# A change to a kernel

A Trainium2 kernel in raw Bass. Each change is traced through the code before it is run; then its result is given, and at the end why.

## The inputs

From the reference program:

~~~python
D_MODEL = 1024
BATCH = 1
SEQ = 256
DEPTH = 4
N_MIXERS = 3
EXPAND = 2
D_INNER = EXPAND * D_MODEL
CONF_KERNEL = 31
SHORT_KERNEL = 3
FOX_HEADS = 16
FOX_HEAD_DIM = D_INNER // FOX_HEADS
Q_BLOCK = 128
NORM_EPS = 1e-6
N_A = (DEPTH + 2) // 3
N_B = (DEPTH + 1) // 3
N_C = DEPTH // 3
DEPTH_2 = 1
HEAD_DIM = 64
REL_BUCKETS = 32
REL_MAX_DIST = 2048
A_HEADS = 8
A_IDX_HEADS = 4
A_IDX_DIM = 64
A_TOPK_MAX = 256
B_HEADS = 8
B_KV_HEADS = 2
B_GROUP = B_HEADS // B_KV_HEADS
B_CMP_LEN = 32
B_CMP_STRIDE = 16
B_SEL_LEN = 64
B_SEL_TOPK_MAX = 16
B_WINDOW = 512
B_Q_BLOCK = 64
C_GROUPS = ((128, 1), (512, 4), (2048, 16))
C_HEADS_PER_GROUP = 4
C_HEADS = C_HEADS_PER_GROUP * len(C_GROUPS)
C_PAD = 2048
REL_HEADS = A_HEADS + B_HEADS + C_HEADS
D_FF = ((8 * D_MODEL + 3 * 256 - 1) // (3 * 256)) * 256
IN_TOTAL = sum(IN_SIZES)
_gather_rows = jax.vmap(lambda a, i: a[i])
_drawn_inputs = setup_inputs
def setup_inputs(seed=0):
    out = dict(first_inputs(seed))
    for name, value in second_inputs(seed + 1).items():
        if name != "x":
            out[name + "_2"] = value
    return out
def setup_inputs(seed=0):
    import zlib
    import numpy as np
    out = dict(_drawn_inputs(seed))
    spreads = {}
    factors = {'a_conv_b': 3.17,
     'a_ln_b': 5.69,
     'b_q_norm': 3.242,
     'b_k_norm': 3.532,
     'qk_norm_g_2': 2.785}
    for name, (base, spread) in spreads.items():
        noise = np.random.default_rng([zlib.crc32(name.encode()), seed]).standard_normal(out[name].shape)
        drawn = base * np.exp(spread * noise) if base else spread * noise
        out[name] = jnp.asarray(drawn.astype(out[name].dtype))
    for name, factor in factors.items():
        out[name] = (out[name] * factor).astype(out[name].dtype)
    return out
~~~

## The kernel

This version passes the check below. Parts that the changes do not touch are left out, as marked.

~~~python
from contextlib import ExitStack
import numpy as np
import concourse.bass as bass
from concourse import mybir
F32 = mybir.dt.float32
F32R = mybir.dt.float32r
ALU = mybir.AluOpType
ACT = mybir.ActivationFunctionType
AX = mybir.AxisListType.X
P = 128
S = 256
TB = S // P
D = 1024
KD = D // P
# ... lines 15 to 20 left out
TAPS_POOL = TAPS - TAPS_DVE
# ... lines 22 to 61 left out
    for tb in range(TB):
# ... lines 63 to 78 left out
def program(nc, t, out):
    ctx = ExitStack()
    with ctx:
        place = [(nc.sbuf_base + 31) // 32 * 32]
        def sb(name, cols, rows=P, dt=F32):
# ... lines 84 to 88 left out
        def sem(name):
            return ctx.enter_context(nc.semaphore(name))
        cst = sb("cst", C_END)
        ident = cst[:, C_ID:C_ID + P]
        ones = cst[:, C_ONE:C_ONE + P]
        blk64 = cst[:, C_B64:C_B64 + P]
        xT = sb("xT", KD * S)[:, :].rearrange("p (k t) -> p k t", t=S)
        sqb = sb("sqb", KD * S)[:, :].rearrange("p (k t) -> p k t", t=S)
# ... lines 97 to 99 left out
        std = sb("std", 2 * S)
        rr = sb("rr", 2 * S)
# ... lines 102 to 119 left out
        m_hl = over("m_hl", at_vb, 2 * KD)
        std_r = over("std_r", at_std, 2).rearrange("p k t -> p (k t)")
        def mixt(i):
            if i < 8:
                return sqb[:, i:i + 2, :]
# ... lines 125 to 131 left out
        small = sb("small", 256)
        s_r = over("s_r", place[0], 18).rearrange("p k t -> p (k t)")
        scratch = sb("scratch", 4608)
        qk_flat = qk[:, :, :, :].rearrange("p g a t -> p (g a t)")
        rows = qk_flat[:, 0:11 * P].rearrange("p (r c) -> p r c", c=P)
# ... lines 137 to 142 stand in the diff
        accp = scratch[:, 1924:1924 + 4 * S].rearrange("p (r a w) -> p r a w", a=2, w=S)
        sg = scratch[:, 2948:2948 + 2 * S].rearrange("p (r w) -> p r w", w=S)
        sq4 = scratch[:, 3460:3460 + 4 * S].rearrange("p (r w) -> p r w", w=S)
        Lb = scratch[:, 0:6 * 384].rearrange("p (r w) -> p r w", w=384)
        PT = scratch[:, 2304:2304 + 6 * 384].rearrange("p (r w) -> p r w", w=384)
        bank = [ctx.enter_context(nc.psum_tensor(f"bank{i}", [P, 512], F32)) for i in range(8)]
# ... lines 149 to 153 left out
        def norm_g(i, k):
            return cols[:, 8 * i + k:8 * i + k + 1]
# ... lines 156 to 158 left out
        eps = small[:, 0:1]
        gq = small[:, 1:6]
        fb = small[0:FH, 8:9]
        gate_s = small[:, 16:16 + TB * 24].rearrange("p (b n) -> p b n", b=TB)
        mstat = small[:, 64:64 + 18].rearrange("p (r n) -> p r n", r=3)
        nstat = small[:, 84:84 + 18].rearrange("p (r n) -> p r n", r=3)
        sstat = small[:, 104:104 + 18].rearrange("p (r n) -> p r n", r=3)
# ... lines 166 to 171 stand in the diff
        unit_loaded = [sem(f"unit_loaded{i}") for i in range(RING)]
        half_done = sem("half_done")
        hi_done = sem("hi_done")
        lo_dve = sem("lo_dve")
        lo_pool = sem("lo_pool")
        y_raw = sem("y_raw")
        y_hid = sem("y_hid")
        y_split = sem("y_split")
# ... lines 180 to 185 stand in the diff
        set_dve = sem("set_dve")
        tab_done = sem("tab_done")
        tab_copied = sem("tab_copied")
# ... lines 189 to 191 left out
        x_done = sem("x_done")
        sq_done = sem("sq_done")
        ss_done = sem("ss_done")
        std_done = sem("std_done")
        rr_done = sem("rr_done")
# ... lines 197 to 295 left out
        def lo_to(eng, engine, at, mine, done, h_last):
            while at[0] <= min(h_last, len(halves) - 1):
                h = at[0]
                u, src, k, n, dve = halves[h]
                if is_split(h) and dve == mine:
                    eng.wait_ge(hi_done, n_hi[h])
                    engine.tensor_tensor(piece(wlo, h)[:, :, 0:n], src, piece(whi, h)[:, :, 0:n].bitcast(F32),
                                         ALU.subtract).then_inc(done, 1)
# ... lines 304 to 316 left out
        NPH = 6
# ... lines 318 to 424 left out
        GAIN = [0, 2, 3, 1, 4, 5]
        rms_bank = [bank[7 if ph in (0, 2) else 3 if ph == 1 else 2] for ph in range(NPH)]
        def rms_square(act, ph, g):
            act.wait_ge(x_done, 4 * ph + g + 1)
            nc.scalar.activation(sqb[:, 2 * g:2 * g + 2, :], xT[:, 2 * g:2 * g + 2, :], ACT.Square).then_inc(sq_done, 1)
        sq_folded = sem("sq_folded")
        def rms_fold(dve, ph, i):
            dve.wait_ge(sq_done, 4 * ph + i + 2)
            wait(dve, sq_folded, 2 * ph - 1 if i else 0)
            nc.vector.tensor_tensor(sqb[:, 0:2, :], sqb[:, 0:2, :], sqb[:, 2 * i + 2:2 * i + 4, :], ALU.add).then_inc(sq_folded, 1)
# ... lines 435 to 438 left out
        def raw_high(act, ph, g):
            act.wait_ge(x_done, 4 * ph + g + 1)
            for k in (2 * g, 2 * g + 1):
                nc.scalar.activation(xh[:, k, :], xT[:, k, :], ACT.Identity, scale=norm_g(GAIN[ph], k)).then_inc(rh_done, 1)
        def raw_low(dve, ph, g):
            for k in (2 * g, 2 * g + 1):
                dve.wait_ge(rh_done, KD * RAW.index(ph) + k + 1)
                nc.vector.scalar_tensor_tensor(xl[:, k, :], xT[:, k, :], norm_g(GAIN[ph], k), xh[:, k, :].bitcast(F32),
                                               ALU.mult, ALU.subtract).then_inc(rl_done, 1)
# ... lines 448 to 465 stand in the diff
                nc.scalar.activation(gq[:, i:i + 1], cols[:, src:src + 1], ACT.Copy, scale=scale).then_inc(gq_done, 1)
        TABLES = ((0, 16), (16, 4), (20, 4), (24, 4))
# ... lines 468 to 471 left out
        def early_rows(pe):
            pe.wait_ge(early_rows_loaded, 16 * 7)
            nc.tensor.transpose(bank[5][:, 0:96], rows[0:96, 1, :], ident[0:96, 0:96]).then_inc(set_done, 1)
            for i in range(4):
                mm = nc.tensor.transpose(bank[6][:, 124 * i:124 * i + 124], rows[0:124, 3 + i, :], ident[0:124, 0:124])
            mm.then_inc(set_done, 1)
# ... lines 478 to 483 stand in the diff
                mm = nc.tensor.transpose(bank[3][:, 124 * i:124 * i + 124], rows[0:124, 7 + i, :], ident[0:124, 0:124])
            mm.then_inc(set_done, 1)
        def tables(pe, vs):
# ... lines 487 to 491 left out
                pe.wait_ge(tab_copied, 2)
            for v in vs:
# ... lines 494 to 517 stand in the diff
            act.wait_ge(ss_done, ph + 1)
            nc.scalar.activation(std[:, 0:S], rms_bank[ph][:, 0:S], ACT.Sqrt, scale=1.0 / D, bias=eps).then_inc(std_done, 1)
        def norm_high(act, ph, g, u):
            act.wait_ge(xr_done, KD * ph + 2 * g + 2)
            if ph == 1:
                act.wait_ge(half_done, u + 2 * g + 2)
            elif g < 3:
# ... lines 525 to 527 left out
            nc.scalar.copy(xh[:, 2 * g:2 * g + 2, :], sqb[:, 2 * g:2 * g + 2, :]).then_inc(xh_done, 1)
        def norm_low(dve, ph, g):
            dve.wait_ge(xh_done, 4 * RESPLIT.index(ph) + g + 1)
# ... lines 531 to 540 stand in the diff
        def rms_dve(dve, ph):
            dve.wait_ge(std_done, ph + 1)
            nc.vector.reciprocal(rr[:, 0:S], std[:, 0:S]).then_inc(rr_done, 1)
            dve.wait_ge(rr_done, ph + 1)
        def norm_dve_all(dve, ph, ks=range(KD)):
            for k in ks:
                nc.vector.scalar_tensor_tensor(sqb[:, k, :], xT[:, k, :], norm_g(GAIN[ph], k), rr[:, 0:S],
                                               ALU.mult, ALU.mult).then_inc(xr_done, 1)
        def raw_scale(dve, ph, i, g, u, to):
            group_done(dve, u)
            nc.vector.tensor_tensor(to.rearrange("p (a t) -> p a t", t=S), bank[g % 2][:, :].rearrange("p (a t) -> p a t", t=S),
                                    rr_both(), ALU.mult).then_inc(raw_ev, 1)
        def raw_wait(eng, ph, i):
            eng.wait_ge(raw_ev, RAW_EV[ph] + i + 1)
        def proj_raw(pe, g, u, ph, opens=False, ends=False):
            b = f_bank if g is None else take_bank(pe, g)
            for a, h in enumerate(hs(u)):
# ... lines 558 to 560 left out
                for k in range(KD):
                    if opens and a == 0:
                        pe.wait_ge(rl_done, KD * RAW.index(ph) + k + 1)
                    nc.tensor.matmul(o, wh[:, k, :], xh[:, k, :], start=(k == 0), stop=False)
                    nc.tensor.matmul(o, wh[:, k, :], xl[:, k, :], start=False, stop=False)
                    mm = nc.tensor.matmul(o, wl[:, k, :], xh[:, k, :], start=False, stop=(k == KD - 1))
                    if ends and h == last(u) and k in (1, 3, 5):
                        mm.then_inc(raw_used, 1)
                    if opens and a == 0 and k == KD - 3:
                        rms_pe(pe, ph)
                mm.then_inc(half_done, 1)
        def products(out, pairs):
            n = len(pairs)
            for i, ((lh, ll), (rh, rl)) in enumerate(pairs):
                nc.tensor.matmul(out, lh, rh, start=(i == 0), stop=False)
# ... lines 576 to 582 stand in the diff
                if is_split(h):
                    split_ready(pe, h)
                    wh, wl = piece(whi, h), piece(wlo, h)
                else:
                    landed(pe, u)
                for k in range(KD):
                    if first and a == 0 and is_split(h):
                        pe.wait_ge(xn_done, 4 * RESPLIT.index(ph) + k // 2 + 1)
                    elif first and a == 0:
                        pe.wait_ge(xr_done, KD * ph + k + 1)
                    if not is_split(h):
                        mm = nc.tensor.matmul(o, halves[h][1][:, k, :], sqb[:, k, :], start=(k == 0), stop=(k == KD - 1))
                        continue
                    nc.tensor.matmul(o, wh[:, k, :], xh[:, k, :], start=(k == 0), stop=False)
# ... lines 597 to 602 stand in the diff
            w = units[u][0]
            for tb in range(TB):
                for k in range(KD):
                    mm = nc.tensor.matmul(b[:, tb * S:tb * S + w], sqb[:, k, tb * P:(tb + 1) * P], raw(u, KD)[:, k, :],
                                          start=(k == 0), stop=(k == KD - 1))
# ... lines 608 to 613 left out
        def out_unit(pe, n, i, hi, lo, nk, ready, base):
            kb, g, u = n["out"][i]
            b = out_bank(n, g)
            if i == 0 and n.get("by_k"):
                for k in range(KD):
# ... lines 619 to 629 left out
            for a, h in enumerate(hs(u)):
# ... lines 631 to 633 left out
                for k in range(KD):
# ... lines 635 to 637 left out
                    first, end = kk == 0 and a == 0, kk == nk - 1
# ... lines 639 to 676 left out
        def out_dve(dve, n):
            end = n["out"][-1][0]
            for kb, g, u in n["out"]:
                if kb < end or g < 3:
                    dve_ahead(dve, u)
                if kb == end:
# ... lines 683 to 687 left out
                    nc.vector.tensor_tensor(xT[:, 2 * g:2 * g + 2, :], out_bank(n, g)[:, :].rearrange("p (a t) -> p a t", t=S),
                                            xT[:, 2 * g:2 * g + 2, :], ALU.add).then_inc(x_done, 1)
# ... lines 690 to 696 left out
        def out_dve_ffn(dve, n):
            for i, (g, us) in enumerate(n["out"]):
                dve_ahead(dve, us[-1])
                group_done(dve, us[-1])
                nc.vector.tensor_tensor(xT[:, 2 * i:2 * i + 2, :], bank[g % 2][:, :].rearrange("p (a t) -> p a t", t=S),
                                        xT[:, 2 * i:2 * i + 2, :], ALU.add).then_inc(x_done, 1)
# ... lines 703 to 722 left out
            nc.scalar.activation(zb[:, 2 * i:2 * i + 2, :], z_bank(n, i)[:, :].rearrange("p (a t) -> p a t", t=S),
                                 ACT.Silu).then_inc(sz_done, 1)
# ... lines 725 to 731 stand in the diff
                if c % 4 == 0 and c:
                    conf_z(act, n, c // 4 - 1)
                g, u = n["vg"][c]
# ... lines 735 to 747 left out
            def square(c):
                act.wait_ge(conv_done, j * KE + c + 1)
                wait(act, sqm_done, j * KE + c - 3)
                nc.scalar.activation(sq4[:, c % 4, :], yb[:, c, :], ACT.Square).then_inc(sqd_done, 1)
            sigmoid(0)
            for c in range(KE):
                act.wait_ge(u_done, j * KE + c + 1)
                for i in range(TAPS_POOL):
# ... lines 756 to 766 left out
                    bias = cols[:, ROWB + j * KE + c:ROWB + j * KE + c + 1] if i == 0 else 0.0
                    nc.scalar.activation(tmp[:, m % 4, :], src, ACT.Identity, scale=taps[:, j, k, c:c + 1],
                                         bias=bias).then_inc(tmp_done, 1)
                if j == 0 and c == 4:
                    write_skew(act)
                if c == 2:
                    act.wait_ge(m0_done, j + 1)
                    nc.scalar.activation(shift, bank[6][:, 0:S], ACT.Copy, scale=-1.0 / P).then_inc(shift_done, 1)
# ... lines 775 to 778 left out
            nc.scalar.activation(std[:, 0:S], std[:, 0:S], ACT.Sqrt, bias=eps).then_inc(lstd_done, 1)
            for c in range(KE + 2):
# ... lines 781 to 793 left out
                nc.scalar.activation(yb[:, c, :], yb[:, c, :], ACT.Silu, scale=lg, bias=lb).then_inc(act_done, 1)
# ... lines 795 to 800 left out
        def conf_pool(pool, n):
            j = n["j"]
            lo_pool_to(pool, last(n["vg"][0][1]))
            for c in range(KE):
                first = (j * KE + c) * TAPS_POOL
                for i in range(2, TAPS_POOL):
# ... lines 807 to 809 left out
                    pool.wait_ge(tmp_done, first + i + 1)
# ... lines 811 to 815 left out
                    if i >= 4:
                        pool.wait_ge(tap_done, first + (1 if i == 4 else 4 if i == 5 else i - 1))
                    a = tmp[:, (first + i - 2) % 4, :] if i < 4 else to
                    nc.gpsimd.tensor_tensor(to, a, tmp[:, (first + i) % 4, :], ALU.add)\
                        .then_inc(tap_done, 3 if i == 3 else 1)
                pool.wait_ge(tap_done, first + TAPS_POOL)
                nc.gpsimd.tensor_tensor(accp[:, c % 2, 0, :], accp[:, c % 2, 0, :], accp[:, c % 2, 1, :], ALU.add).then_inc(pool_sum, 1)
            for c in range(KE):
# ... lines 824 to 829 left out
                nc.gpsimd.tensor_tensor(y_slot(pool, n["y0"] + c), yb[:, c, :], zb[:, c, :], ALU.mult).then_inc(y_raw, 1)
            lo_pool_to(pool, last(n["out"][-1][2]))
        def conf_dve(dve, n):
            j = n["j"]
            for r in range(3):
# ... lines 835 to 841 stand in the diff
                g, u = n["vg"][0]
                raw_scale(dve, n["ph"], 0, g, u, bank[g % 2][:, :])
            def gated(c):
                g, u = n["vg"][c]
# ... lines 846 to 848 left out
                nc.vector.tensor_tensor(up[:, c % 3, TAPS - 1:UPW], bank[g % 2][:, 0:S], sg[:, c % 2, :],
                                        ALU.mult).then_inc(u_done, 1)
            def join(c):
                done = raw_done if c < 3 else conv_done
                dve.wait_ge(pool_sum, j * KE + c + 1)
                chain(dve, nc.vector.tensor_tensor(yb[:, c, :], acc[c % 2][:, 0, :], accp[:, c % 2, 0, :], ALU.add))
                nc.vector.tensor_tensor(yb[:, c, :], acc[c % 2][:, 1, :], yb[:, c, :], ALU.add).then_inc(done, 1)
                dve.wait_ge(done, 3 * j + c + 1 if c < 3 else j * KE + c + 1)
            gated(0)
            dve.wait_ge(rows_copied, 3)
            for c in range(KE + 1):
# ... lines 860 to 882 left out
                if c == 2:
                    dve.wait_ge(shift_done, j + 1)
                    for i in range(2):
                        dve.wait_ge(raw_done, 3 * j + i + 1)
                        nc.vector.tensor_tensor(yb[:, i, :], yb[:, i, :], shift, ALU.add).then_inc(conv_done, 1)
                if c == 3:
                    dve.wait_ge(raw_done, 3 * j + 3)
                    nc.vector.tensor_tensor(yb[:, 2, :], yb[:, 2, :], shift, ALU.add).then_inc(conv_done, 1)
# ... lines 891 to 895 left out
            nc.vector.scalar_tensor_tensor(std[:, 0:S], bank[6][:, 0:S], 1.0 / E, std[:, 0:S], ALU.mult, ALU.subtract).then_inc(var_done, 1)
            chain(dve, nc.vector.tensor_scalar(negm, bank[7][:, 0:S], -1.0 / E, None, ALU.mult))
            def centre(c):
                nc.vector.tensor_tensor(yb[:, c, :], yb[:, c, :], negm, ALU.add).then_inc(dc_done, 1)
# ... lines 900 to 902 left out
            chain(dve, nc.vector.reciprocal(rstd, std[:, 0:S]))
            for c in range(KE + 3):
# ... lines 905 to 910 left out
                if c < KE:
                    dve.wait_ge(dc_done, j * KE + c + 1)
                    nc.vector.tensor_tensor(yb[:, c, :], yb[:, c, :], rstd, ALU.mult).then_inc(dn_done, 1)
                if c >= 3:
                    y_low(dve, n["y0"] + c - 3, y_hi[:, c - 3, :], y_lo[:, c - 3, :])
            out_dve(dve, n)
# ... lines 917 to 924 stand in the diff
                if c == KE - 1:
                    mm.then_inc(mean_done, 1)
            def squares_of(c):
                pe.wait_ge(sqd_done, j * KE + c + 1)
                nc.tensor.matmul(bank[6][:, 0:S], ones, sq4[:, c % 4, :], start=(c == 0), stop=(c == KE - 1)).then_inc(sqm_done, 1)
            for c in range(KE):
# ... lines 931 to 942 stand in the diff
                    nc.tensor.matmul(bank[6][:, 0:S], ones, yb[:, 0, :], start=True, stop=True).then_inc(m0_done, 1)
                if c % 4 == 3:
# ... lines 945 to 947 left out
                    proj_T(pe, *n["z"][i], at=z_bank(n, i))
# ... lines 949 to 954 left out
            proj_T(pe, *n["z"][4])
# ... lines 956 to 1007 left out
        def scores_dve(dve, A, j):
            job = A.jobs[j]
            r = j % 3
            for i, part in enumerate(job["parts"]):
# ... lines 1012 to 1017 left out
                for tb, (c0, c1) in enumerate(spans(part)):
                    bias = Lb[:, p % 6, c0:c1] if "lay" in part else part["bias"](tb)
# ... lines 1020 to 1022 left out
            dve.wait_ge(A.ttr_done, 2 * A.first[j + 1])
# ... lines 1024 to 1029 left out
            nc.vector.tensor_scalar(d, m, -1.0, 1e29, ALU.mult, ALU.min).then_inc(A.nm_done, 1)
        def exps_act(act, A, j):
# ... lines 1032 to 1034 left out
            for i, part in enumerate(job["parts"]):
                p = A.first[j] + i
                for tb, (c0, c1) in enumerate(spans(part)):
                    nm = nstat[:, r, tb:tb + 1] if job.get("joint") else nstat[:, r, 3 * tb + i:3 * tb + i + 1]
                    nc.scalar.activation(Lb[:, p % 6, c0:c1], Lb[:, p % 6, c0:c1], ACT.Exp, bias=nm, scale=1.0,
                                         accum_out=sstat[:, r, 3 * tb + i:3 * tb + i + 1]).then_inc(A.exp_done, 1)
        def norm_dve(dve, A, j):
# ... lines 1042 to 1044 left out
            dve.wait_ge(A.exp_done, 2 * A.first[j + 1])
# ... lines 1046 to 1136 left out
        def fox_act(act, n):
# ... lines 1138 to 1140 left out
            def gates_log(act):
                raw_wait(act, n["ph"], 0)
                nc.scalar.activation(fw[:, 0, :], fw[:, 1, :], ACT.Identity, bias=fb).then_inc(f_e, 1)
# ... lines 1144 to 1146 left out
                nc.scalar.activation(fw[:, 1, :], fw[:, 1, :], ACT.Exp, scale=-1.0).then_inc(f_e, 1)
                act.wait_ge(f_e, 3)
                nc.scalar.activation(fw[:, 1, :], fw[:, 1, :], ACT.Ln, bias=1.0).then_inc(f_e, 1)
            def root(stage):
                act.wait_ge(f_ss, 8 * stage + 8)
                nc.scalar.activation(ssr, bank[7][0:FH, :], ACT.Sqrt, scale=1.0 / FD, bias=eps[0:FH, :]).then_inc(f_std, 1)
            def high(stage):
                act.wait_ge(f_rr, stage + 1)
                nc.scalar.copy(rr_hl[stage][0:FH, :], rr[0:FH, :]).then_inc(f_hi, 1)
            for G in range(4):
                for i, u in enumerate(n["qk"][G]):
# ... lines 1158 to 1167 left out
                    if (G, i) == (1, 1):
                        act.wait_ge(f_ct, 1)
                        nc.scalar.copy(c_cols, bank[6][:, 0:TB * FH]).then_inc(f_cols, 1)
# ... lines 1171 to 1179 left out
                for b in range(4):
# ... lines 1181 to 1183 left out
                    nc.scalar.activation(fsq[b].rearrange("p (r t) -> p r t", t=S), qk[:, h:h + 2, G % 2, :], ACT.Square).then_inc(f_sq, 1)
# ... lines 1185 to 1214 left out
        def fox_dve(dve, n):
# ... lines 1216 to 1218 left out
            nc.vector.tensor_tensor(fw[:, 1, :], f_bank[0:FH, 0:S], rr[0:FH, 0:S], ALU.mult).then_inc(raw_ev, 1)
            norm_dve_all(dve, n["ph"], (0, 1))
            nc.vector.tensor_scalar(rr_hl[0], cst[0:c_rows, 0:2 * S], 0.0, None, ALU.mult).then_inc(f_c, 1)
            nc.vector.tensor_scalar(rr_hl[1], cst[0:c_rows, 0:2 * S], 0.0, None, ALU.mult).then_inc(f_c, 1)
            nc.vector.tensor_tensor(c_sel, ident[0:c_rows, 0:FH], ident[0:c_rows, 32:32 + FH], ALU.add).then_inc(f_c, 1)
            def scale(s):
# ... lines 1225 to 1227 left out
                for r in range(2):
                    at = qk[:, 2 * m + r, a, :]
                    nc.vector.scalar_tensor_tensor(at, at, gain, rb_bank(s)[:, r * S:(r + 1) * S], ALU.mult, ALU.mult).then_inc(f_n, 1)
            def inverse(stage):
                dve.wait_ge(f_std, stage + 1)
                nc.vector.reciprocal(rr[0:FH, :], ssr).then_inc(f_rr, 1)
# ... lines 1234 to 1714 left out
        def mixers_dve(dve, n):
            rms_dve(dve, n["ph"])
            lo_dve_to(dve, last(n["in"][1][2]))
            for i in range(4):
# ... lines 1719 to 1730 left out
                nc.vector.tensor_tensor(qk[:, SLOTS[i][0], :, :], bank[g % 2][:, :].rearrange("p (a t) -> p a t", t=S),
                                        rr_both(), ALU.mult).then_inc(m_ev, 1)
# ... lines 1733 to 1748 left out
            for m in range(8):
# ... lines 1750 to 1755 left out
                if h == 0:
                    nc.vector.tensor_scalar(at, rel4[:, m % 4, 0:w], vflat[:, tb, V_IW:V_IW + 1], None, ALU.mult).then_inc(i_a, 1)
                else:
                    nc.vector.scalar_tensor_tensor(at, rel4[:, m % 4, 0:w], vflat[:, tb, V_IW + h:V_IW + h + 1], at,
                                                   ALU.mult, ALU.add).then_inc(i_a, 1)
            dve.wait_ge(i_a, 8)
            for tb in range(TB):
                at = isc[:, 0:P] if tb == 0 else isc[:, P:3 * P]
                mk = cst[:, C_MASK + P:C_MASK + S] if tb == 0 else cst[:, C_MASK:C_MASK + S]
                nc.vector.tensor_tensor(at, at, mk, ALU.add).then_inc(i_a, 1)
            dve.wait_ge(i_a, 10)
            done = [0, 0]
            cnt = 0
            for r in range(TOPK // 8):
                for tb in range(TB):
                    at = isc[:, 0:P] if tb == 0 else isc[:, P:3 * P]
                    wait(dve, i_top, done[tb])
# ... lines 1773 to 1775 left out
                for tb in range(TB):
                    at = isc[:, 0:P] if tb == 0 else isc[:, P:3 * P]
                    wait(dve, i_top, done[tb])
# ... lines 1779 to 1782 left out
            for tb in range(TB):
                at = slice(0, P) if tb == 0 else slice(P, 3 * P)
                nc.vector.tensor_scalar(amask[:, at], isc[:, at], -2.0e38, NEG, ALU.is_gt, ALU.mult).then_inc(i_m, 1)
            nc.vector.tensor_copy(ident_r, ident).then_inc(i_m, 1)
            dve.wait_ge(m_std, 1)
            nc.vector.reciprocal(rr[0:32, :], std[0:32, :]).then_inc(m_rr, 1)
# ... lines 1789 to 1791 left out
            nc.vector.scalar_tensor_tensor(kcT, kraw, cols[:, QK2 + 3:QK2 + 4], kstd, ALU.mult, ALU.mult).then_inc(k_fin, 1)
            dve.wait_ge(m_hi, 3)
            nc.vector.tensor_tensor(mrr_lo, rr[0:32, :], mrr_hi.bitcast(F32), ALU.subtract).then_inc(m_lo, 1)
            gain = {0: cols[:, QK2 + 1:QK2 + 2], AQ: gq[:, 1:2], BQ: gq[:, 2:3], KS: cols[:, QK2 + 3:QK2 + 4],
                    CQ: gq[:, 3:4], CK: cols[:, QK2 + 5:QK2 + 6]}
            def scale(m, q, b):
# ... lines 1798 to 1802 left out
                nc.vector.scalar_tensor_tensor(flat, flat, gcol, b[:, 0:wd], ALU.mult, ALU.mult).then_inc(m_n, 1)
# ... lines 1804 to 1813 left out
            for j in range(NJ + 2):
# ... lines 1815 to 1823 left out
                if j >= 2 and jobs[j - 2]["half"] == 1:
                    tile = jobs[j - 2]["tile"]
                    dve.wait_ge(AM.pv_done, AM.first[j - 1])
# ... lines 1827 to 1829 left out
            for p, (h, _, _, _) in enumerate(n["br"]):
# ... lines 1831 to 1834 left out
                nc.vector.tensor_tensor(gt, gt, br_bank(p)[:, :].rearrange("p (a t) -> p a t", t=S), ALU.mult).then_inc(br_used, 1)
                dve.wait_ge(br_used, p + 1)
                if 4 <= p < 8:
                    nc.vector.tensor_tensor(gt, gt, mixt(2 * (p - 4)), ALU.add).then_inc(br_sum, 1)
                if p >= 8:
                    dve.wait_ge(br_sum, p - 7)
                    nc.vector.tensor_tensor(gt, gt, mixt(2 * (p - 4)), ALU.add).then_inc(mixed, 1)
# ... lines 1842 to 1851 left out
        def mixers_pe(pe, n):
# ... lines 1853 to 1868 left out
            for i, (kind, g, u) in enumerate(n["in"]):
                if i < 4:
                    proj_raw(pe, g, u, n["ph"], i == 0, i == 3)
                elif kind == "nat":
                    if i == 4:
                        pe.wait_ge(xr_done, KD * n["ph"] + KD)
# ... lines 1875 to 1905 left out
                if i == 9:
# ... lines 1907 to 1909 left out
                    for g2 in range(B_G):
                        nc.tensor.transpose(bank[5][0:NCMP, 64 + 64 * g2:128 + 64 * g2], vcT[0:64, g2 * NCMP:(g2 + 1) * NCMP],
                                            ident[0:64, 0:64]).then_inc(k_mm, 1)
# ... lines 1913 to 1973 left out
        def ffn_dve(dve, n):
            rms_dve(dve, n["ph"])
            for i, (g, u) in enumerate(n["gu"]):
# ... lines 1977 to 1987 left out
                nc.vector.tensor_tensor(y_slot(dve, n["y0"] + i), src[:, S:2 * S], sg[:, i % 2, :], ALU.mult).then_inc(y_raw, 1)
# ... lines 1989 to 1999 left out
        row_src = [("a_norm", 0, 0, 16), ("b_norm", 0, 16, 8), ("c_norm", 0, 24, 8), ("norm1_g_2", 0, 32, 8), ("norm2_g_2", 0, 40, 8)]
        block = ctx.enter_context(nc.Block())
        @block.sync
        def _(sp):
            def load(dst, src, done):
                sp.dma_start(dst, src).then_inc(done, 16)
# ... lines 2006 to 2009 left out
            def early_load():
                for i, name in enumerate(("a_conv_b", "a_ln_g", "a_ln_b")):
                    load(rows[32 * i:32 * i + 32, 1, :], t[name].rearrange("a (k p) -> (a k) p", p=P), early_rows_loaded)
                for i in range(4):
                    taps_load(i, early_rows_loaded)
            def late_load():
                for name, r, r0, nr in row_src[1:]:
                    load(rows[r0:r0 + nr, r, :], t[name].rearrange("a (k p) -> (a k) p", p=P), late_rows_loaded)
                load(rows[48:49, 0, :], t["b_q_norm"], late_rows_loaded)
                load(rows[49:50, 0, :], t["b_k_norm"], late_rows_loaded)
                for i in range(2):
                    load(rows[50:56, 0, i * HD:(i + 1) * HD], t["qk_norm_g_2"][0], late_rows_loaded)
                load(rows[56:88, 0, :], t["nsa_cmp_pos_2"][0].rearrange("w (l q) d -> (w l) (q d)", q=2), late_rows_loaded)
                load(rows[0:48, 2, :], t["c_conv_w"][0].rearrange("a (k p) -> (a k) p", p=P), late_rows_loaded)
                for i in range(4, 8):
                    taps_load(i, late_rows_loaded)
                load(hot, t["hot"], table_loaded)
                load(small[0:32, 224:224 + HEADS2], t["rel_bias_2"], table_loaded)
                load(cst[:, 2 * P:C_END], t["cst"][:, 2 * P:C_END], rest_loaded)
                load(fb, t["b_f_bias"].rearrange("a h -> h a"), rest_loaded)
# ... lines 2030 to 2037 stand in the diff
                    if is_split(h):
                        sp.wait_ge(hi_done, n_hi[h])
# ... lines 2040 to 2050 left out
        def _(pool):
            nc.gpsimd.memset(eps, EPS).then_inc(set_pool, 1)
            pool.wait_ge(set_pool, 1)
            nc.gpsimd.memset(small[32:33, 224:224 + HEADS2], 1.0).then_inc(set_pool, 1)
            pool.wait_ge(set_pool, 2)
            conf_pool(pool, conf0)
            lo_pool_to(pool, last(short["out"][-1][2]))
            conf_pool(pool, conf1)
# ... lines 2059 to 2074 stand in the diff
            conf_pe(pe, conf1)
            mixers_pe(pe, mixers)
            ffn_pe(pe, ffn)
            for i in range(4):
                pe.wait_ge(x_done, 4 * NPH + i + 1)
                for a in range(2):
                    for tb in range(TB):
                        k = 2 * i + a
                        mm = nc.tensor.transpose(bank[2 + i][:, a * S + tb * P:a * S + (tb + 1) * P], xT[:, k, tb * P:(tb + 1) * P], ident)
# ... lines 2084 to 2092 stand in the diff
            conf_dve(dve, conf1)
# ... lines 2094 to 2106 stand in the diff
            short_act(act, short)
            conf_act(act, conf1)
            mixers_act(act, mixers)
            ffn_act(act, ffn)
            ov = out[0].rearrange("(b p) d -> p b d", p=P)
            for i in range(4):
                act.wait_ge(set_dve, 2 * i + 2)
                act.dma_start(ov[:, :, 2 * i * P:(2 * i + 2) * P], xnat[:, :, 2 * i * P:(2 * i + 2) * P]).then_inc(out_stored, 16)
# ... lines 2115 to 2135 left out
~~~

## The check

Each version is built for the chip and then run in the instruction-level simulator with its race detector on. The run must end, and the outputs must be finite and agree with the reference within bounds. A version can fail by a data race, a semaphore race, a deadlock, NaN or inf, wrong values, a read of memory that it has not written, or a refusal by the build. The simulator fills memory that was never written with NaN and refuses most reads of bytes that still belong to an earlier tile.

## Change 1, to the kernel above

~~~diff
--- before.py
+++ after.py
@@ -137,6 +137,7 @@
         hot = qk_flat[0:33, 11 * P:11 * P + 4 * TABLE]
         tabs = qk_flat[0:16, 11 * P + 4 * TABLE:11 * P + 8 * TABLE].rearrange("p (v j) -> p v j", j=TABLE)
         xnat = yb[:, 0:8, :].rearrange("p k t -> p (k t)").rearrange("p (b d) -> p b d", b=TB)
+        xs = qk_flat[:, 4480:4480 + TB * D].rearrange("p (b d) -> p b d", b=TB)
         UPW = TAPS - 1 + S
         up = scratch[:, 0:3 * UPW].rearrange("p (r w) -> p r w", w=UPW)
         tmp = scratch[:, 900:900 + 4 * S].rearrange("p (r w) -> p r w", w=S)
@@ -166,6 +167,8 @@
         fstat = small[:, 124:124 + 18].rearrange("p (r n) -> p r n", r=3)
         jstat = small[:, 144:144 + 12].rearrange("p (r n) -> p r n", r=3)
         best = small[:, 160:160 + 2 * 8].rearrange("p (r n) -> p r n", r=2)
+        x_part = small[:, 208:212].rearrange("p (i b) -> p i b", b=TB)
+        x_total, x_std, x_rstd, x_warm = small[:, 212:214], small[:, 214:216], small[:, 216:218], small[:, 218:219]
         ident_loaded, gain_loaded, x_loaded = sem("ident_loaded"), sem("gain_loaded"), [sem(f"x_loaded{i}") for i in range(2)]
         early_rows_loaded, late_rows_loaded = sem("early_rows_loaded"), sem("late_rows_loaded")
         table_loaded, rest_loaded = sem("table_loaded"), sem("rest_loaded")
@@ -180,6 +183,7 @@
         xr_done = sem("xr_done")
         xh_done = sem("xh_done")
         set_done = sem("set_done")
+        gain_tr, xs_done, xs_tr, raw_tr = sem("gain_tr"), [sem("xs_by_act"), sem("xs_by_dve")], sem("xs_tr"), sem("raw_tr")
         rows_copied = sem("rows_copied")
         gq_done = sem("gq_done")
         set_pool = sem("set_pool")
@@ -448,18 +452,18 @@
         def rr_both():
             return rr[:, 0:S].unsqueeze(1).to_broadcast((P, 2, S))
         def gain_copy(act):
-            act.wait_ge(set_done, 5)
+            act.wait_ge(gain_tr, 1)
             nc.scalar.copy(cols[:, 0:16], bank[4][:, 0:16]).then_inc(rows_copied, 1)
         def early_rows_copy(act):
-            act.wait_ge(set_done, 6)
+            act.wait_ge(set_done, 1)
             nc.scalar.copy(cols[:, 88:184], bank[5][:, 0:96]).then_inc(rows_copied, 1)
-            act.wait_ge(set_done, 7)
+            act.wait_ge(set_done, 2)
             nc.scalar.copy(convw[:, 0:496], bank[6][:, 0:496]).then_inc(rows_copied, 1)
         def late_rows_copy(act):
-            act.wait_ge(set_done, 8)
+            act.wait_ge(set_done, 3)
             nc.scalar.copy(cols[:, 16:88], bank[6][:, 16:88])
             nc.scalar.copy(cols[:, 184:232], bank[6][:, 184:232]).then_inc(rows_copied, 1)
-            act.wait_ge(set_done, 9)
+            act.wait_ge(set_done, 4)
             nc.scalar.copy(convw[:, 496:992], bank[3][:, 0:496]).then_inc(rows_copied, 1)
             act.wait_ge(rows_copied, 4)
             for i, (src, scale) in enumerate(((FQ, FD ** -0.5), (QK2, HD ** -0.5), (QK2 + 2, HD ** -0.5), (QK2 + 4, HD ** -0.5))):
@@ -478,6 +482,7 @@
         def late_rows(pe):
             pe.wait_ge(late_rows_loaded, 16 * 14)
             pe.wait_ge(rows_copied, 3)
+            pe.wait_ge(x_done, 4)
             nc.tensor.transpose(bank[6][:, 0:88], rows[0:88, 0, :], ident[0:88, 0:88])
             nc.tensor.transpose(bank[6][:, 184:232], rows[0:48, 2, :], ident[0:48, 0:48]).then_inc(set_done, 1)
             for i in range(4):
@@ -494,24 +499,65 @@
                 h0, nh = TABLES[v]
                 nc.tensor.matmul(bank[(2, 7)[v % 2]][0:nh, 0:TABLE], small[0:33, 224 + h0:224 + h0 + nh],
                                  hot[:, v * TABLE:(v + 1) * TABLE], start=True, stop=True).then_inc(tab_done, 1)
-        def full_norm_act(act, ph):
-            for g in range(0 if ph == 0 else 3, 4):
-                rms_square(act, ph, g)
-            if ph == 0:
-                gain_copy(act)
-            act.wait_ge(ss_done, ph + 1)
-            nc.scalar.activation(std[:, 0:S], rms_bank[ph][:, 0:S], ACT.Sqrt, scale=1.0 / D, bias=eps).then_inc(std_done, 1)
-            if ph == 0:
-                early_rows_copy(act)
-        def full_norm_dve(dve, ph):
-            dve.wait_ge(std_done, ph + 1)
-            nc.vector.reciprocal(rr[:, 0:S], std[:, 0:S]).then_inc(rr_done, 1)
-            dve.wait_ge(rr_done, ph + 1)
-            if ph == 0:
-                dve.wait_ge(rows_copied, 1)
+        def halves_of(i):
+            return slice(i * D // 2, (i + 1) * D // 2)
+        def first_norm_act(act):
+            nc.scalar.activation(x_warm, eps, ACT.Sqrt)
+            for i in range(2):
+                act.wait_ge(x_loaded[i], 16)
+                nc.scalar.activation(sqb[:, 2 * i:2 * i + 2, :].rearrange("p k t -> p (k t)"), xnat[:, 0, halves_of(i)], ACT.Square,
+                                     accum_out=x_part[:, i, 0:1]).then_inc(sq_done, 1)
+                if i == 0:
+                    gain_copy(act)
+            act.wait_ge(ss_done, 1)
+            nc.scalar.activation(x_std, x_total, ACT.Sqrt, scale=1.0 / D, bias=eps).then_inc(std_done, 1)
+            act.wait_ge(rr_done, 1)
+            for i in range(2):
+                nc.scalar.activation(xs[:, 0, halves_of(i)], xnat[:, 0, halves_of(i)], ACT.Identity, scale=x_rstd[:, 0:1]).then_inc(xs_done[0], 1)
+            early_rows_copy(act)
+        def first_norm_dve(dve):
+            for i in range(2):
+                dve.wait_ge(x_loaded[i], 16)
+                at = xnat[:, 1, halves_of(i)]
+                nc.vector.scalar_tensor_tensor(sqb[:, 4 + 2 * i:6 + 2 * i, :].rearrange("p k t -> p (k t)"), at, 1.0, at, ALU.mult, ALU.mult,
+                                               accum_out=x_part[:, i, 1:2]).then_inc(sq_done, 1)
+            dve.wait_ge(sq_done, 4)
+            nc.vector.tensor_tensor(x_total, x_part[:, 0, :], x_part[:, 1, :], ALU.add).then_inc(ss_done, 1)
+            dve.wait_ge(std_done, 1)
+            nc.vector.reciprocal(x_rstd, x_std).then_inc(rr_done, 1)
+            dve.wait_ge(rr_done, 1)
+            for i in range(2):
+                nc.vector.tensor_scalar(xs[:, 1, halves_of(i)], xnat[:, 1, halves_of(i)], x_rstd[:, 1:2], None, ALU.mult).then_inc(xs_done[1], 1)
+            dve.wait_ge(rows_copied, 1)
             for k in range(KD):
-                nc.vector.scalar_tensor_tensor(sqb[:, k, :], xT[:, k, :], norm_g(GAIN[ph], k), rr[:, 0:S],
-                                               ALU.mult, ALU.mult).then_inc(xr_done, 1)
+                dve.wait_ge(xs_tr, k // 2 + 1)
+                nc.vector.tensor_scalar(sqb[:, k, :], bank[k // 2][:, k % 2 * S:k % 2 * S + S], norm_g(GAIN[0], k), None,
+                                        ALU.mult).then_inc(xr_done, 1)
+            for i in range(4):
+                dve.wait_ge(raw_tr, i + 1)
+                nc.vector.tensor_copy(xT[:, 2 * i:2 * i + 2, :], bank[RAW_X[i]][:, :].rearrange("p (a t) -> p a t", t=S)).then_inc(x_done, 1)
+        RAW_X = (2, 3, 5, 7)
+        def natural_to(pe, i, b, at, done):
+            for a in range(2):
+                for tb in range(TB):
+                    k = 2 * i + a
+                    mm = nc.tensor.transpose(b[:, a * S + tb * P:a * S + (tb + 1) * P], at[:, tb, k * P:(k + 1) * P], ident)
+            mm.then_inc(done, 1)
+        def first_norm_pe(pe):
+            pe.wait_ge(ident_loaded, 16)
+            pe.wait_ge(gain_loaded, 16)
+            nc.tensor.transpose(bank[4][:, 0:16], rows[0:16, 0, :], ident[0:16, 0:16]).then_inc(gain_tr, 1)
+            for i in range(4):
+                for by in xs_done:
+                    pe.wait_ge(by, i // 2 + 1)
+                natural_to(pe, i, bank[i], xs, xs_tr)
+        def raw_x(pe):
+            pe.wait_ge(xr_done, KD)
+            for i in range(4):
+                if RAW_X[i] == 5:
+                    early_rows(pe)
+                    pe.wait_ge(rows_copied, 2)
+                natural_to(pe, i, bank[RAW_X[i]], xnat, raw_tr)
         def rms_act(act, ph):
             rms_square(act, ph, 3)
             raw_high(act, ph, 3)
@@ -531,10 +577,9 @@
             nc.vector.tensor_tensor(xl[:, 2 * g:2 * g + 2, :], sqb[:, 2 * g:2 * g + 2, :],
                                     xh[:, 2 * g:2 * g + 2, :].bitcast(F32), ALU.subtract).then_inc(xn_done, 1)
         def rms_pe(pe, ph):
-            if ph:
-                pe.wait_ge(sq_folded, 2 * ph)
-            for k in range(KD) if ph == 0 else (0, 1, 6, 7):
-                if ph == 0 or k == 6:
+            pe.wait_ge(sq_folded, 2 * ph)
+            for k in (0, 1, 6, 7):
+                if k == 6:
                     pe.wait_ge(sq_done, 4 * ph + k // 2 + 1)
                 mm = nc.tensor.matmul(rms_bank[ph][:, 0:S], ones, sqb[:, k, :], start=(k == 0), stop=(k == 7))
             mm.then_inc(ss_done, 1)
@@ -576,7 +621,7 @@
                 nc.tensor.matmul(out, lh, rl, start=False, stop=False)
                 mm = nc.tensor.matmul(out, ll, rh, start=False, stop=(i == n - 1))
             return mm
-        def proj_T(pe, g, u, first=False, ph=0, at=None):
+        def proj_T(pe, g, u, first=False, ph=0, at=None, between=None):
             b = at if at is not None else take_bank(pe, g)
             for a, h in enumerate(hs(u)):
                 o = b[:, a * S:(a + 1) * S]
@@ -597,6 +642,8 @@
                     nc.tensor.matmul(o, wh[:, k, :], xl[:, k, :], start=False, stop=False)
                     mm = nc.tensor.matmul(o, wl[:, k, :], xh[:, k, :], start=False, stop=(k == KD - 1))
                 mm.then_inc(half_done, 1)
+                if between and a == 0:
+                    between(pe)
         def proj_N(pe, g, u):
             b = take_bank(pe, g)
             landed(pe, u)
@@ -725,7 +772,7 @@
         def conf_act(act, n):
             j = n["j"]
             if j == 0:
-                full_norm_act(act, n["ph"])
+                first_norm_act(act)
             else:
                 rms_act(act, n["ph"])
             def sigmoid(c):
@@ -835,7 +882,7 @@
                 nc.vector.memset(up[:, r, 0:TAPS - 1], 0.0).then_inc(pad_done, 1)
             dve.wait_ge(pad_done, 3 * j + 3)
             if j == 0:
-                full_norm_dve(dve, n["ph"])
+                first_norm_dve(dve)
             else:
                 rms_dve(dve, n["ph"])
                 norm_dve_all(dve, n["ph"])
@@ -917,8 +964,7 @@
         def conf_pe(pe, n):
             j = n["j"]
             if j == 0:
-                rms_pe(pe, n["ph"])
-                early_rows(pe)
+                first_norm_pe(pe)
             def sum_of(c):
                 pe.wait_ge(conv_done, j * KE + c + 1)
                 mm = nc.tensor.matmul(bank[7][:, 0:S], ones, yb[:, c, :], start=(c == 0), stop=(c == KE - 1))
@@ -931,12 +977,13 @@
                 if j == 1 and c == 0:
                     proj_raw(pe, *n["vg"][c], n["ph"], True)
                 else:
-                    proj_T(pe, *n["vg"][c], c == j, n["ph"])
-                if j == 0 and c == 0:
+                    proj_T(pe, *n["vg"][c], c == j, n["ph"], between=raw_x if (j, c) == (0, 0) else None)
+                if j == 0 and c == 1:
                     late_rows(pe)
-                elif j == 0 and c < 3:
+                if j == 0 and 1 <= c < 3:
+                    pe.wait_ge(x_done, 4)
                     tables(pe, (2 * c - 2, 2 * c - 1))
-                elif j == 0 and c == 3:
+                if j == 0 and c == 3:
                     pe.wait_ge(tab_copied, 4)
                 if c == 3:
                     pe.wait_ge(raw_done, 3 * j + 1)
@@ -2030,8 +2077,6 @@
             load(cst[:, 0:2 * P], t["cst"][:, 0:2 * P], ident_loaded)
             for i in range(2):
                 load(xnat[:, :, i * D // 2:(i + 1) * D // 2], xv[:, :, i * D // 2:(i + 1) * D // 2], x_loaded[i])
-            name, r, r0, nr = row_src[0]
-            load(rows[r0:r0 + nr, r, :], t[name].rearrange("a (k p) -> (a k) p", p=P), gain_loaded)
             for u, (_, parts) in enumerate(units):
                 if u >= RING:
                     h = last(u - RING)
@@ -2059,16 +2104,6 @@
             lo_pool_to(pool, len(halves) - 1)
         @block.tensor
         def _(pe):
-            pe.wait_ge(ident_loaded, 16)
-            for i in range(4):
-                pe.wait_ge(x_loaded[i // 2], 16)
-                for a in range(2):
-                    for tb in range(TB):
-                        k = 2 * i + a
-                        mm = nc.tensor.transpose(bank[i][:, a * S + tb * P:a * S + (tb + 1) * P], xnat[:, tb, k * P:(k + 1) * P], ident)
-                mm.then_inc(set_done, 1)
-            pe.wait_ge(gain_loaded, 16)
-            nc.tensor.transpose(bank[4][:, 0:16], rows[0:16, 0, :], ident[0:16, 0:16]).then_inc(set_done, 1)
             conf_pe(pe, conf0)
             fox_pe(pe, fox)
             short_pe(pe, short)
@@ -2084,9 +2119,6 @@
                 mm.then_inc(set_done, 1)
         @block.vector
         def _(dve):
-            for i in range(4):
-                dve.wait_ge(set_done, i + 1)
-                nc.vector.tensor_copy(xT[:, 2 * i:2 * i + 2, :], bank[i][:, :].rearrange("p (a t) -> p a t", t=S)).then_inc(x_done, 1)
             conf_dve(dve, conf0)
             fox_dve(dve, fox)
             short_dve(dve, short)
@@ -2094,13 +2126,15 @@
             mixers_dve(dve, mixers)
             ffn_dve(dve, ffn)
             for i in range(4):
-                dve.wait_ge(set_done, 10 + i)
+                dve.wait_ge(set_done, 5 + i)
                 src = bank[2 + i][:, :].rearrange("p (a b d) -> p b a d", a=2, b=TB)
                 dst = xnat[:, :, 2 * i * P:(2 * i + 2) * P].rearrange("p b (a d) -> p b a d", a=2)
                 for tb in range(TB):
                     nc.vector.tensor_copy(dst[:, tb, :, :], src[:, tb, :, :]).then_inc(set_dve, 1)
         @block.scalar
         def _(act):
+            name, r, r0, nr = row_src[0]
+            act.dma_start(rows[r0:r0 + nr, r, :], t[name].rearrange("a (k p) -> (a k) p", p=P)).then_inc(gain_loaded, 16)
             act.wait_ge(set_pool, 1)
             conf_act(act, conf0)
             fox_act(act, fox)
~~~

### Trace

1. Hunks in order.
- @137: new view `xs` = `qk_flat[:, 4480:6528]`.
- @166: `x_part`, `x_total`, `x_std`, `x_rstd`, `x_warm` in `small[:, 208:219]`.
- @180: semaphores `gain_tr`, `xs_by_act`, `xs_by_dve`, `xs_tr`, `raw_tr`.
- @448: `gain_copy` waits `gain_tr`; `set_done` waits 6..9 become 1..4.
- @478: `late_rows` waits `x_done` 4.
- @494: `first_norm_act/dve/pe`, `natural_to`, `raw_x`; banks 0-3, 4, 5, 7; `sqb`, `xs`, `xT`.
- @531: `rms_pe` loses phase 0.
- @576, @597: `between` hook after half a == 0.
- @725, @835, @917: the new first-norm calls.
- @931: `raw_x` inside c = 0; `late_rows` moves to c = 1; `tables` waits `x_done` 4.
- @2030, @2094: gain load moves from SP to ACT; final `set_done` waits become 5+i.
- @2059, @2084: opening transposes and copies removed.

2. Counts. `set_done`: `early_rows` gives 1, 2; `late_rows` 3, 4; final transposes 5..8, matching `5 + i`. Phase 0 totals: `sq_done` 2+2 = 4, `ss_done` 1, `std_done` 1, `rr_done` 1, `xr_done` 8, `x_done` 4, as before. `sq_done` now has two producers, but the only phase-0 wait is for the full 4, so no partial value is waited on.

3. Placement. `rows` ends at 11·128 = 1408; `tabs` ends at 1408 + 8·TABLE. TABLE is left out; 4480 equals that end for TABLE = 384. `small[208:219]` lies between `best` (160:176) and the rel-bias columns from 224. No printed view overlaps it.

4. Squares. ACT writes `sqb` k 0:2 and 2:4, DVE k 4:6 and 6:8, each 512 columns wide like `halves_of(i)`. `x_part[:, i, 0]` comes from ACT, `[:, i, 1]` from DVE; the sum waits `sq_done` 4. `x_std` waits `ss_done` 1; the reciprocal waits `std_done` 1; both users of `x_rstd` wait `rr_done` 1. `eps` is covered by `act.wait_ge(set_pool, 1)`. `x_warm` is written and never read. DVE's later overwrite of `sqb` follows its `sq_done` 4 and `rr_done` 1 waits, which covers both writers.

5. Values. `xnat[:, tb]` holds tokens on partitions, so `x_rstd[:, tb]` is per token; `natural_to` puts feature chunk k = 2i+a at column a·S + tb·P, and DVE reads `bank[k // 2][:, k % 2 * S ...]`. Group i needs columns 256i..256i+256, half i//2, matching `wait_ge(by, i // 2 + 1)`. The gain read follows `rows_copied` 1. Indices agree.

6. Does the first projection overwrite bank 0 while DVE still reads it? Printed uses give `bank[g % 2]`; `take_bank` is left out. Take g = 0. The matmul k = 0 into `b[:, 0:S]` waits `xr_done` 1 in the unsplit branch. That means DVE has finished k = 0, which read `bank[0][:, 0:256]`. DVE k = 1 then reads `bank[0][:, 256:512]`, with only `xs_tr` 1 in front, already met. PE writes columns 0:256 of the same bank, on all 128 partitions, with no wait for `xr_done` 2. The bytes differ, but the Trainium skill, "PSUM — Partial Sum Buffer", states that two engines on one bank and quadrant collide even at disjoint columns, and that guards must go by bank.

7. Was that closed before? In the old code the reads of banks 0-3 were the `xT` copies, all complete (`x_done` → `sq_done` → `ss_done`) before any projection. The change moves the bank reads into the very loop that raises `xr_done`, so that chain is gone. For g odd: PE k = 0 writes `bank[1][:, 0:256]` after `xr_done` 1, while DVE k = 2 reads the same bytes later; this would be a same-byte race and wrong data. Either parity has an unordered pair in the unsplit branch.

8. Is c = 0 of layer 0 unsplit? The split branch waits `xn_done` via `RESPLIT.index(ph)`. Neither the removed `full_norm_*` nor the new functions call `norm_high`/`norm_low` for phase 0, and `norm_high` treats ph 1 and later phases only by its printed branches. `is_split` is left out; the printed lines point to the unsplit branch with `xr_done` k+1. No printed line makes PE wait `xr_done` 2 before k = 0.

9. `raw_x`. It waits `xr_done` 8, so banks 2, 3 are free of DVE reads. i = 0, 1 fill banks 2, 3. i = 2: `early_rows` writes bank 5 columns 0:96 and bank 6; PE waits `rows_copied` 2, ACT's copy out of bank 5, before overwriting it. ACT reaches `early_rows_copy` right after the `xs` writes, so no cycle forms. i = 3 fills bank 7. DVE copies each after `raw_tr` i+1. Half a = 1 writes `bank[0][:, 256:512]` after `xr_done` 8, which covers DVE k = 1.

10. Later bank users. `late_rows` writes banks 6, 3 after `rows_copied` 3 and `x_done` 4; `tables` writes banks 2, 7 after `x_done` 4. `proj_T` at c = 1 runs before that wait but uses `bank[g % 2]`, read by DVE only up to `xr_done` 4. z banks first appear at c = 3, behind the `x_done` wait. Bank 4's gain copy precedes `rows_copied` 1.

11. `xnat` aliases `yb[0:8]`. `join(0)` writes `yb` on DVE after its `raw_tr` 4 wait and after `xs_tr`, which follows ACT's reads through `xs_by_act`; both readers are done. The `rows[0:16, 0]` load on ACT and SP's late loads to rows 16 onward are disjoint; `rows[0:88, 0]` is read after `gain_loaded`.

12. `late_rows` now comes after proj c = 1. Where ACT calls `late_rows_copy` is left out; ACT needs `set_done` 3, PE needs `x_done` 4 from DVE, which finishes that before `gated(0)`. Proj c = 1 needs weights and bank 1, neither printed as depending on the late copy. No cycle follows from printed lines.

13. Legality. `accum_out` on an activation is used for Exp already with an fp32 [P,1] target; the DVE `scalar_tensor_tensor` has both SBUF inputs at partition 0, and `tensor_scalar` reads one PSUM input. ACT may issue a plain DMA. The Trainium skill does not say how the builder treats `accum_out` on `scalar_tensor_tensor`, leaving a small refusal risk.

14. Weighing. Counts, values and the raw path close. The open item is step 6: PE's first projection matmul into bank 0 after `xr_done` 1 against DVE's read of the other half of bank 0 that yields `xr_done` 2, unordered on every schedule and overlapping in time if the weights have landed. A detector working by bytes alone, or a wait inside `take_bank`, would let it pass. The forecast is a PSUM bank conflict reported as a data race.

Verdict before the run: it fails with a data race (chance of passing: 42 in 100).

### Result

The version failed with a data race.

~~~text
PsumBankConflict: PSUM bank conflict (core 0): PE WRITE(bank0) and the earlier DVE READ(bank0) both use PSUM bank 0, partitions 0-31, and nothing orders them: the earlier instruction is DVE instruction #11 and engine PE is only synchronized with DVE instructions through #10.
Prior Instruction I-13099 : DVE TensorScalarPtr wait:S[xs_tr]>=1 out=[dt.float32@sqb_51_set+256:[[2048, 128], [1, 256]]] in=[dt.float32@bank0_set+256:[[512, 128], [1, 256]], dt.float32@cols_67_set+1:[[232, 128], [1, 1]]] op0=AluOpType.mult reverse0=False op1=AluOpType.bypass reverse1=False apply_transpose=False is_tensor_scalar_addr=False is_scalar_tensor_tensor=False is_tensor_tensor_scan=False negate_second_output=False  update:S[xr_done]++1
Current Instruction I-2242 :  PE Matmult wait:S[xr_done]>=1 out=[dt.float32@bank0_set:[[512, 128], [1, 256]]] in=[dt.float32@sqb_51_set:[[2048, 128], [1, 256]], dt.float32@ring_56_set:[[6144, 128], [1, 128]]] start_tensor_calc=True stop_tensor_calc=False tile_size=(128, 128) tile_position=(0, 0) 
~~~

## Trying a fix

Step 6 found this fault. In the message, DVE instruction #11 is the `k = 1` scaling, which waits `xs_tr` >= 1 and reads `bank0` from column 256; I-2242 is the first projection matmul, whose `xr_done` >= 1 reaches only #10. The first write needs `xr_done` 2.

~~~diff
--- before.py
+++ after.py
@@ -635,5 +635,5 @@
                         pe.wait_ge(xn_done, 4 * RESPLIT.index(ph) + k // 2 + 1)
                     elif first and a == 0:
-                        pe.wait_ge(xr_done, KD * ph + k + 1)
+                        pe.wait_ge(xr_done, KD * ph + max(k, 1) + 1)
                     if not is_split(h):
                         mm = nc.tensor.matmul(o, halves[h][1][:, k, :], sqb[:, k, :], start=(k == 0), stop=(k == KD - 1))
~~~

At k = 0 the wait becomes `xr_done` 2, so both DVE reads of bank 0 precede the first matmul; later k keep their counts. DVE raises 2 without needing that projection, so no cycle opens, and other phases only wait one chunk longer. `raw_x` already waits for all 8. The remaining risk is a second fault hidden behind this one: the moved `late_rows` against left-out bank users, or the aliased `xs` and `xnat`. A pass is likely. Chance of passing: 80 in 100.

The patched version passed the check.

The run confirms that a first wait for two chunks orders the reported pair and that no second fault stops this check; the patched version was not run on a chip. It cures the fault. It removes the overlap of the first matmul with the second scaling, which was the fault itself. Any other unsplit call with `first` set also waits one chunk more at k = 0; a wait for `xr_done` 2 in `conf_pe` under `j == 0` would spare them (not run).

## Why change 1 failed

The Trainium skill, "PSUM — Partial Sum Buffer", sets the rule: guard by bank and quadrant, so a matmul's write must be ordered against another engine's reads of the same bank and quadrant, not only against reads of its own columns. Before the change, the `xT` copies out of banks 0 to 3 finished ahead of the projection through `x_done`, `sq_done` and `ss_done`. On a chip, an overlap in time raises `PSUM_COLLISION` and can give the reader wrong data (not run).

The trace in hindsight. The forecast was right, and step 6 decided it. Steps 6 and 8 rested on the left-out `take_bank` and `is_split`, step 3 on a TABLE of 384 that is not printed, step 12 on the unprinted call of `late_rows_copy`. The message confirms bank 0, the unsplit branch, no covering wait in `take_bank`, and a check by bank. The patched version keeps `accum_out` on `scalar_tensor_tensor` and the moved `late_rows`, so the refusal doubt of step 13 and the cycle doubt of step 12 close for this check.

To carry over. When a change stages data in PSUM banks and drains them piece by piece in the loop that releases the next matmul group, check that this group's output bank is not one still being drained. Disjoint columns of one bank and quadrant still need an ordering between the two engines.
